# A change to a kernel

A Trainium2 kernel in Tile for eight cores. Each change is traced through the code before it is run; then its result is given, and at the end why.

## The inputs

From the reference program:

~~~python
D_MODEL = 1024
BATCH = 1
SEQ = 2048
DEPTH = 1
CHUNK = 64
D_MIX = D_MODEL
HEAD_DIM = 64
N_HEADS_A = 8
N_HEADS_B = 8
D_A = N_HEADS_A * HEAD_DIM
D_B = N_HEADS_B * HEAD_DIM
SG_BLOCK = 128
Q_BLOCK = 128
D_FF = 2816
CONV_W = 3
EPS = 1e-6
D_IN = 2 * D_A + 3 * D_B + N_HEADS_B
kernel_name = "hymba_gmlp_fox_convffn"
_drawn_inputs = setup_float32
def setup_float32(seed: int = 0) -> dict:
    key = jax.random.key(0)
    ks = jax.random.split(key, 14)
    L = DEPTH
    nrm = jax.random.normal
    return {
        "x": nrm(ks[0], (BATCH, SEQ, D_MODEL), jnp.float32),
        "norm_mix_g": 1.0 + 0.02 * nrm(ks[1], (L, D_MODEL), jnp.float32),
        "w_in": nrm(ks[2], (L, D_MODEL, D_IN), jnp.float32) * D_MODEL ** -0.5,
        "f_bias": 3.0 + 0.5 * nrm(ks[3], (L, N_HEADS_B), jnp.float32),
        "sg_ln_g": 1.0 + 0.02 * nrm(ks[4], (L, N_HEADS_A, HEAD_DIM), jnp.float32),
        "sg_w": nrm(ks[5], (L, N_HEADS_A, SG_BLOCK, SG_BLOCK), jnp.float32) * SG_BLOCK ** -0.5,
        "sg_b": 1.0 + 0.1 * nrm(ks[6], (L, N_HEADS_A, SG_BLOCK), jnp.float32),
        "w_out": nrm(ks[7], (L, D_MIX, D_MODEL), jnp.float32) * D_MIX ** -0.5,
        "norm_ffn_g": 1.0 + 0.02 * nrm(ks[8], (L, D_MODEL), jnp.float32),
        "w_up": nrm(ks[9], (L, D_MODEL, 2 * D_FF), jnp.float32) * D_MODEL ** -0.5,
        "w_conv": nrm(ks[10], (L, CONV_W, 2 * D_FF), jnp.float32) * CONV_W ** -0.5,
        "b_conv": 0.02 * nrm(ks[11], (L, 2 * D_FF), jnp.float32),
        "w_down": nrm(ks[12], (L, D_FF, D_MODEL), jnp.float32) * D_FF ** -0.5,
        "norm_final_g": 1.0 + 0.02 * nrm(ks[13], (D_MODEL,), jnp.float32),
    }
def setup_float32(seed=0):
    import zlib
    import numpy as np
    out = dict(_drawn_inputs(seed))
    spreads = {}
    factors = {'norm_mix_g': 3.347,
     'sg_ln_g': 7.966,
     'norm_ffn_g': 12.255,
     'b_conv': 24.799,
     'norm_final_g': 20.645,
     'sg_b': 2.865}
    for name, (base, spread) in spreads.items():
        noise = np.random.default_rng([zlib.crc32(name.encode()), seed]).standard_normal(out[name].shape)
        drawn = base * np.exp(spread * noise) if base else spread * noise
        out[name] = __import__('jax').numpy.asarray(drawn.astype(out[name].dtype))
    for name, factor in factors.items():
        out[name] = (out[name] * factor).astype(out[name].dtype)
    return out
def setup_inputs():
    return {k: jnp.asarray(v).astype(jnp.bfloat16) for k, v in setup_float32(0).items()}
~~~

## The kernel

This version passes the check below.

~~~python
import numpy as np
import concourse.bass as bass
from concourse import mybir
from concourse.kernels.custom_comms.operand import get_peer_info
from concourse.libnrt import PhysicalAddress, logical_to_physical_core_id
BF = mybir.dt.bfloat16
F32 = mybir.dt.float32
AF = mybir.ActivationFunctionType
ALU = mybir.AluOpType
AX = mybir.AxisListType
NEG = -1.0e30
EPS = 1e-6
GROUPS = [list(range(8))]
NJ = 22
HC = 24
def input_shard_spec():
    return {"x": (None, ("core_a", "core_b", "hbm"), None)}
def kernel(tc, ins, outs):
    ET = mybir.EngineType
    with tc.manual_schedule(engines={ET.PE, ET.Activation, ET.DVE, ET.SP}):
        _kernel(tc, ins, outs)
def _kernel(tc, ins, outs):
    nc = tc.nc
    out = outs[0]
    V, S, P, T = nc.vector, nc.scalar, nc.gpsimd, nc.tensor
    SYNC = mybir.DependencyInfo(mybir.DependencyClass.Sync, mybir.DependencyReason.DATA)
    def gate(dma, on):
        tc.add_manual_dep(dma.ins, on.ins.name, SYNC, reason="pace the weight loads")
    cpool_cm = tc.sbuf_pool(name="const", bufs=1)
    cpool = cpool_cm.__enter__()
    big_cm = tc.sbuf_pool(name="big", bufs=1)
    big = big_cm.__enter__()
    WO, LATE, X2 = 45056, 45056 + 16384, 45056 + 16384 + 24576
    xs = cpool.tile([128, 2, 1024], BF, name="xs")
    ident = cpool.tile([128, 128], BF, name="ident")
    mask_ts = cpool.tile([128, 128], BF, name="mask_ts")
    mask_st = cpool.tile([128, 128], BF, name="mask_st")
    w_out = big.tile([128, 8, 1024], BF, name="w_out", offset=WO)
    o_last = big.tile([128, 4, 7, 256], BF, name="o_last", offset=WO)
    w_up = [cpool.tile([128, 8, 2, 256], BF, name=f"w_up{c}") for c in range(8)]
    w_up += [big.tile([128, 8, 2, 256], BF, name=f"w_up{c}", offset=LATE + 8192 * (c - 8)) for c in range(8, 11)]
    x2 = big.tile([128, 2, 1024], F32, name="x2", offset=X2)
    prm_a = cpool.tile([128, 24], F32, name="prm_a")
    prm_b = cpool.tile([128, 88], F32, name="prm_b")
    prm_c = cpool.tile([128, 88], F32, name="prm_c")
    gfin = cpool.tile([128, 1024], BF, name="gfin")
    eps = cpool.tile([128, 1], F32, name="eps")
    mhalf = cpool.tile([128, 1], F32, name="mhalf")
    hm = [[cpool.tile([128, 4, 130], BF, name=f"hm{m}{h}") for h in range(2)] for m in range(2)]
    halo_s = cpool.tile([128, 16], BF, name="halo_s")
    halo_r = cpool.tile([128, 9, 16], BF, name="halo_r")
    w_vf = big.tile([128, 8, 520], BF, name="w_vf", offset=0)
    w_qk = [big.tile([128, 8, 512], BF, name=f"w_qk{w}", offset=8320 + 8192 * w) for w in range(2)]
    w_ua = [big.tile([128, 8, 512], BF, name=f"w_ua{w}", offset=8320 + 16384 + 8192 * w) for w in range(2)]
    PT = [big.tile([128, n * 512], BF, name=f"PT{n}", offset=o)
          for n, o in ((1, 31744), (2, 29696), (3, 26624), (4, 35840), (5, 21504), (6, 15360), (7, 8192), (8, 0))]
    w_dn = [big.tile([128, 2, 1024], BF, name=f"w_dn{c}", offset=4096 * c) for c in range(11)]
    r8 = lambda ap: ap.rearrange("(k p) -> k p", p=128)
    prm_in_a = cpool.tile([24, 128], BF, name="prm_in_a")
    fb = cpool.tile([128, 8], BF, name="fb")
    nc.scalar.dma_start(out=prm_in_a[0:8, :], in_=r8(ins["norm_mix_g"][0]))
    nc.scalar.dma_start(out=fb[:], in_=ins["f_bias"][0].partition_broadcast(128))
    for m in range(2):
        nc.sync.dma_start(out=xs[:, m, :], in_=ins["x"][0, m * 128:(m + 1) * 128, :])
    w_in = ins["w_in"][0].rearrange("(k p) c -> p k c", p=128)
    for h in range(2):
        nc.sync.dma_start(out=w_vf[:, 4 * h:4 * h + 4, :], in_=w_in[:, 4 * h:4 * h + 4, 2048:2568])
    for w in range(2):
        nc.sync.dma_start(out=w_qk[w][:], in_=w_in[:, :, 1024 + 512 * w:1536 + 512 * w])
    for w in (1, 0):
        nc.sync.dma_start(out=w_ua[w][:], in_=w_in[:, :, 512 * w:512 * w + 512])
    pp_cm = tc.psum_pool(name="ps", bufs=1)
    pp = pp_cm.__enter__()
    turn = {"n": 0, "A": 0, "B": 0, "mod": 3}
    def bank(b, name, dt=F32, n=1):
        turn["n"] += 1
        return pp.tile([128, (512 if dt == F32 else 1024) * n], dt, name=f"{name}_{turn['n']}", offset=2048 * b)
    with tc.sbuf_pool(name="st1", bufs=1) as sp:
        def ps_1(name, dt=F32):
            turn["A"] += 1
            return bank((turn["A"] - 1) % turn["mod"], name, dt)
        def ps_2(name, dt=F32):
            turn["B"] += 1
            return bank(3 + 2 * ((turn["B"] - 1) % 2), name, dt, 2)
        def ps_t(name, dt=F32):
            return bank(7, name, dt)
        prm_in_b = sp.tile([88, 128], BF, name="prm_in_b")
        prm_in_c = sp.tile([88, 128], BF, name="prm_in_c")
        sel = sp.tile([128, 2], F32, name="sel")
        ones = sp.tile([128, 128], F32, name="ones")
        negtri = sp.tile([128, 128], F32, name="negtri")
        negone = sp.tile([128, 128], F32, name="negone")
        lng = big.tile([128, 512], BF, name="lng", offset=LATE + 20544)
        sgw = big.tile([128, 8, 128], BF, name="sgw", offset=LATE + 21568)
        S.preload_act_table_set("natural_log_exp_and_others")
        warm = sp.tile([128, 512], BF, name="warm")
        V.memset(ones[:], 1.0)
        V.memset(warm[:], 0.0)
        V.memset(negone[:], -1.0)
        V.memset(eps[:], EPS)
        sel_np = np.zeros((128, 2), np.float32)
        for r0, nr in ((0, 24), (64, 3)):
            sel_np[r0:r0 + nr, 0] = -1.0 * (np.arange(nr) % 3 >= 1)
            sel_np[r0:r0 + nr, 1] = -1.0 * (np.arange(nr) % 3 == 2)
        P.dma_start(out=sel[:], in_=nc.inline_tensor(sel_np, name="sel_tab")[:, :])
        P.affine_select(out=ident[:], in_=ones[:], pattern=[[-1, 128]], compare_op=ALU.is_equal, fill=0.0, base=0,
                        channel_multiplier=1)
        P.affine_select(out=negtri[:], in_=negone[:], pattern=[[1, 128]], compare_op=ALU.is_ge, fill=0.0, base=0,
                        channel_multiplier=-1)
        wps0 = ps_t("warm_ps")
        def warm_up(n):
            for _ in range(n):
                T.matmul(wps0[:, 0:512], lhsT=warm[:, 0:128], rhs=warm[:], start=True, stop=True)
        warm_up(8)
        nc.sync.dma_start(out=lng[:], in_=ins["sg_ln_g"][0].rearrange("h d -> (h d)").partition_broadcast(128))
        nc.sync.dma_start(out=prm_in_b[0:44, :], in_=r8(ins["w_conv"][0, 0]))
        nc.sync.dma_start(out=prm_in_b[44:88, :], in_=r8(ins["w_conv"][0, 1]))
        nc.sync.dma_start(out=prm_in_c[0:44, :], in_=r8(ins["w_conv"][0, 2]))
        nc.sync.dma_start(out=prm_in_c[44:88, :], in_=r8(ins["b_conv"][0]))
        qT = big.tile([128, 2048], BF, name="qT", offset=LATE)
        kT = big.tile([128, 2048], BF, name="kT", offset=LATE + 4096)
        vr = big.tile([128, 16, 65], BF, name="vr", offset=LATE + 8192)
        q_snd = big.tile([64, 8, 256], BF, name="q_snd", offset=LATE + 10272)
        k_snd = big.tile([64, 8, 256], BF, name="k_snd", offset=LATE + 14368)
        c_snd = sp.tile([24, 256], BF, name="c_snd")
        v_snd = big.tile([128, 8, 2, 65], BF, name="v_snd", offset=LATE + 18464)
        pair = lambda x: float(np.array([x * 0x10001], np.uint32).view(np.float32)[0])
        one2, mone2 = pair(0x3F80), pair(0xBF80)
        P.memset(kT[64:128, :].bitcast(F32), 0.0)
        P.memset(qT[64:128, :].bitcast(F32), 0.0)
        P.memset(qT[64:70, :].bitcast(F32), one2)
        P.memset(kT[96:97, :].bitcast(F32), mone2)
        P.memset(v_snd[:, :, :, 64:65], 1.0)
        zeros = sp.tile([128, 128], BF, name="zeros")
        V.memset(zeros[:], 0.0)
        V.memset(mhalf[:], -0.5)
        V.memset(halo_r[:, 0, :], 0.0)
        P.affine_select(out=mask_ts[:], in_=zeros[:], pattern=[[-1, 128]], compare_op=ALU.is_ge, fill=NEG, base=0,
                        channel_multiplier=1)
        P.affine_select(out=mask_st[:], in_=zeros[:], pattern=[[1, 128]], compare_op=ALU.is_ge, fill=NEG, base=0,
                        channel_multiplier=-1)
        P.dma_start(out=sgw[:], in_=ins["sg_w"][0].rearrange("h t s -> t h s"))
        P.dma_start(out=prm_in_a[8:16, :], in_=r8(ins["norm_ffn_g"][0]))
        P.dma_start(out=prm_in_a[16:24, :], in_=ins["sg_b"][0])
        junk = sp.tile([128, 1024], BF, name="junk")
        ss = sp.tile([128, 2], F32, name="ss")
        rs = sp.tile([128, 2], F32, name="rs")
        xn = sp.tile([128, 2, 1024], BF, name="xn")
        hT = sp.tile([128, 8, 256], BF, name="hT")
        tpa = ps_1("tpa", BF)
        T.transpose(tpa[:, 0:8], prm_in_a[0:8, :], ident[0:8, 0:8])
        ssb = sp.tile([128, 2], F32, name="ssb")
        def squares(m, c):
            S.activation(out=junk[:, 0:c], in_=xs[:, m, 0:c], func=AF.Square, accum_out=ss[:, m:m + 1])
            V.tensor_tensor_reduce(out=xn[:, m, c:1024], in0=xs[:, m, c:1024], in1=xs[:, m, c:1024], scale=1.0 / 1024,
                                   scalar=EPS, op0=ALU.mult, op1=ALU.add, accum_out=ssb[:, m:m + 1])
        def rstd(m):
            S.activation(out=rs[:, m:m + 1], in_=ss[:, m:m + 1], func=AF.Ln, bias=ssb[:, m:m + 1], scale=1.0 / 1024)
            S.activation(out=rs[:, m:m + 1], in_=rs[:, m:m + 1], func=AF.Exp, scale=-0.5)
        tps = []
        def turned(m):
            tps.append(ps_2("tpx", BF))
            for k in range(8):
                T.transpose(tps[m][:, k * 128:(k + 1) * 128], xn[:, m, k * 128:(k + 1) * 128], ident[:])
        def to_hT(m, k0, k1):
            V.tensor_tensor(
                out=hT[:, k0:k1, m * 128:m * 128 + 128],
                in0=tps[m][:, 128 * k0:128 * k1].rearrange("p (k t) -> p k t", k=k1 - k0),
                in1=prm_a[:, k0:k1].unsqueeze(2).to_broadcast([128, k1 - k0, 128]),
                op=ALU.mult,
            )
        squares(0, 512)
        rstd(0)
        squares(1, 768)
        for h in range(2):
            V.tensor_scalar(out=xn[:, 0, 512 * h:512 * h + 512], in0=xs[:, 0, 512 * h:512 * h + 512], scalar1=rs[:, 0:1],
                            scalar2=None, op0=ALU.mult)
        V.tensor_copy(out=prm_a[:, 0:8], in_=tpa[:, 0:8])
        turned(0)
        rstd(1)
        S.activation(out=xn[:, 1, :], in_=xs[:, 1, :], func=AF.Copy, scale=rs[:, 1:2])
        warm_up(2)
        for k in range(0, 8, 2):
            to_hT(0, k, k + 2)
        ls = sp.tile([128, 2, 8], F32, name="ls")
        fa = sp.tile([128, 2, 8], F32, name="fa")
        fe = sp.tile([128, 2, 8], F32, name="fe")
        fps = ps_1("fps")
        vps = ps_2("vps")
        for m in range(2):
            for k in range(8):
                T.matmul(vps[:, m * 512:(m + 1) * 512], lhsT=hT[:, k, m * 128:(m + 1) * 128], rhs=w_vf[:, k, 0:512],
                         start=(k == 0), stop=(k == 7))
                if m == 0 and k == 3:
                    turned(1)
                    to_hT(1, 0, 4)
                    for x in range(4, 8):
                        S.activation(out=hT[:, x, 128:256], in_=tps[1][:, x * 128:(x + 1) * 128], func=AF.Copy,
                                     scale=prm_a[:, x:x + 1])
            for k in range(8):
                T.matmul(fps[:, m * 8:m * 8 + 8], lhsT=hT[:, k, m * 128:(m + 1) * 128], rhs=w_vf[:, k, 512:520],
                         start=(k == 0), stop=(k == 7))
        V.tensor_tensor(out=fa[:], in0=fps[:, 0:16].rearrange("p (m h) -> p m h", m=2),
                        in1=fb[:].unsqueeze(1).to_broadcast([128, 2, 8]), op=ALU.add)
        S.activation(out=fe[:], in_=fa[:], func=AF.Abs)
        S.activation(out=fe[:], in_=fe[:], func=AF.Exp, scale=-1.0)
        S.activation(out=fe[:], in_=fe[:], func=AF.Ln, bias=1.0)
        V.scalar_tensor_tensor(out=ls[:], in0=fa[:], scalar=0.0, in1=fe[:], op0=ALU.min, op1=ALU.subtract)
        ls3 = sp.tile([128, 2, 8, 3], F32, name="ls3")
        for m in range(2):
            for e in range(2):
                V.tensor_copy(out=ls3[:, m, 4 * e:4 * e + 4, :],
                              in_=ls[:, m, :].rearrange("p (c e) -> p c e", e=2)[:, :, e].unsqueeze(2).to_broadcast([128, 4, 3]))
        for m in range(2):
            for e in range(2):
                S.copy(out=v_snd[:, 4 * e:4 * e + 4, m, 0:64],
                       in_=vps[:, m * 512:(m + 1) * 512].rearrange("p (c e d) -> p e c d", e=2, d=64)[:, e])
        ch = sp.tile([24, 256], BF, name="ch")
        cm = sp.tile([24, 256], BF, name="cm")
        r1 = sp.tile([24, 256], F32, name="r1")
        def decay():
            cps = ps_1("cps")
            l0 = ls3[:, 0].rearrange("p h a -> p (h a)")
            l1 = ls3[:, 1].rearrange("p h a -> p (h a)")
            T.matmul(cps[0:24, 0:128], lhsT=l0, rhs=negtri[:], start=True, stop=True)
            T.matmul(cps[0:24, 128:256], lhsT=l0, rhs=negone[:], start=True, stop=False)
            T.matmul(cps[0:24, 128:256], lhsT=l1, rhs=negtri[:], start=False, stop=True)
            V.tensor_copy(out=ch[:], in_=cps[0:24, 0:256])
            V.scalar_tensor_tensor(out=r1[:], in0=ch[:], scalar=sel[0:24, 0:1], in1=cps[0:24, 0:256], op0=ALU.mult, op1=ALU.add)
            V.tensor_copy(out=cm[:], in_=r1[:])
            V.scalar_tensor_tensor(out=c_snd[:], in0=cm[:], scalar=sel[0:24, 1:2], in1=r1[:], op0=ALU.mult, op1=ALU.add)
        for w, snd in ((0, q_snd), (1, k_snd)):
            scl = 0.125 if w == 0 else 1.0
            for cp in range(2):
                ps = ps_1("qkps")
                for c in range(2):
                    for k in range(8):
                        T.matmul(ps[:, c * 256:(c + 1) * 256],
                                 lhsT=w_qk[w][:, k, (2 * cp + c) * 128:(2 * cp + c + 1) * 128],
                                 rhs=hT[:, k, :], start=(k == 0), stop=(k == 7))
                for e in range(2):
                    src = ps[64 * e:64 * e + 64, :].rearrange("p (c t) -> p c t", c=2)
                    dst = snd[:, 4 * e + 2 * cp:4 * e + 2 * cp + 2, :]
                    if cp == 0:
                        S.activation(out=dst, in_=src, func=AF.Copy, scale=scl)
                    else:
                        V.tensor_scalar(out=dst, in0=src, scalar1=scl, scalar2=None, op0=ALU.mult)
                if w == 0 and cp == 0:
                    decay()
        with tc.collective(replica_groups=GROUPS, shared_outs=[qT[0:64, :], kT[0:64, :], kT[67:70, :], vr[:]], sems=3) as cc:
            s_c, s_qk, s_v = cc.sems
            n_c = cc.remote_dma_broadcast_einops(
                kT[67:70, :].rearrange("p (r t) -> p r t", r=8), c_snd[:], remote_sem=s_c, rearrange="R (S a) t -> S a R t")
            nv = cc.remote_dma_broadcast_einops(
                vr[:].rearrange("p (r m) d -> p r (m d)", r=8), v_snd[:].rearrange("p s m d -> p s (m d)"),
                remote_sem=s_v, rearrange="R p S f -> S p R f")
            n = cc.remote_dma_broadcast_einops(
                qT[0:64, :].rearrange("p (r t) -> p r t", r=8), q_snd[:], remote_sem=s_qk, rearrange="R p S f -> S p R f")
            n += cc.remote_dma_broadcast_einops(
                kT[0:64, :].rearrange("p (r t) -> p r t", r=8), k_snd[:], remote_sem=s_qk, rearrange="R p S f -> S p R f")
            cc.wait_inc(s_c, n_c, acquire=[kT[67:70, :]])
            cc.wait_inc(s_qk, n, acquire=[qT[0:64, :], kT[0:64, :]])
            cc.wait_inc(s_v, nv, acquire=[vr[:]])
        nmz = sp.tile([128, 16, 98], BF, name="nmz")
        P.memset(nmz[:].rearrange("p i c -> p (i c)").bitcast(F32), 0.0)
        u = sp.tile([128, 2, 512], BF, name="u")
        va = big.tile([128, 2, 512], F32, name="va", offset=X2)
        cen = big.tile([128, 2, 512], F32, name="cen", offset=X2 + 4096)
        vn = sp.tile([128, 2, 512], BF, name="vn")
        ua_ps = {}
        def ua(half, dst, m, k0=0, k1=8):
            if k0 == 0:
                ua_ps[half, m] = ps_2("uaps")
            ps = ua_ps[half, m]
            for k in range(k0, k1):
                T.matmul(ps[:, 0:512], lhsT=hT[:, k, m * 128:(m + 1) * 128], rhs=w_ua[half][:, k, :],
                         start=(k == 0), stop=(k == 7))
            if k1 == 8:
                S.activation(out=dst[:, m, :], in_=ps[:, 0:512], func=AF.Gelu)
        hv = lambda t: t[:].rearrange("p m (h d) -> p (m h) d", d=64)
        mu = sp.tile([128, 16], F32, name="mu")
        var = sp.tile([128, 16], F32, name="var")
        wT = sp.tile([128, 8, 128], BF, name="wT")
        pre = sp.tile([128, 8], F32, name="pre")
        tot = sp.tile([128, 8], F32, name="tot")
        selr = sp.tile([128, 128], F32, name="selr")
        oh = sp.tile([128, 8], BF, name="oh")
        om = sp.tile([128, 8], BF, name="om")
        o1 = sp.tile([128, 8], F32, name="o1")
        ol2 = sp.tile([128, 8, 2], BF, name="ol2")
        P.memset(pre[:], 0.0)
        P.memset(selr[64:70, :], 1.0)
        P.memset(selr[64:67, :], 0.0)
        def offsets():
            V.tensor_copy(out=tot[64:70, :], in_=kT[64:70, :].rearrange("p (r t) -> p r t", r=8)[:, :, 255])
            V.tensor_tensor_scan(out=pre[64:70, 1:8], data0=ones[64:70, 0:7], data1=tot[64:70, 0:7], initial=0.0,
                                 op0=ALU.mult, op1=ALU.add)
            ops = ps_1("ops")
            T.matmul(ops[:, 0:8], lhsT=selr[64:70, :], rhs=pre[64:70, :], start=True, stop=True)
            r3 = slice(64, 67)
            V.tensor_copy(out=oh[r3, :], in_=ops[r3, 0:8])
            V.scalar_tensor_tensor(out=o1[r3, :], in0=oh[r3, :], scalar=sel[r3, 0:1], in1=ops[r3, 0:8], op0=ALU.mult, op1=ALU.add)
            V.tensor_copy(out=om[r3, :], in_=o1[r3, :])
            for e in range(2):
                V.scalar_tensor_tensor(out=ol2[r3, :, e], in0=om[r3, :], scalar=sel[r3, 1:2], in1=o1[r3, :],
                                       op0=ALU.mult, op1=ALU.add)
            V.tensor_copy(out=kT[r3, :].bitcast(F32).rearrange("p (r t) -> p r t", r=8),
                          in_=ol2[r3].rearrange("p r e -> p (r e)").bitcast(F32).unsqueeze(2).to_broadcast([3, 8, 128]))
        part = big.tile([128, 16, 32], F32, name="part", offset=33792)
        def head_sums(dst):
            src, w = hv(va), 32
            while w > 1:
                P.tensor_tensor(out=part[:, :, 0:w], in0=src[:, :, 0:w], in1=src[:, :, w:2 * w], op=ALU.add)
                src, w = part, w // 2
            P.tensor_tensor(out=dst[:], in0=part[:, :, 0], in1=part[:, :, 1], op=ALU.add)
        ua(1, va, 0)
        offsets()
        ua(1, va, 1)
        def conv_prm():
            tpb = ps_1("tpb", BF)
            T.transpose(tpb[:, 0:88], prm_in_b[:], ident[0:88, 0:88])
            T.transpose(tpb[:, 128:216], prm_in_c[:], ident[0:88, 0:88])
            T.transpose(tpb[:, 256:280], prm_in_a[:], ident[0:24, 0:24])
            V.tensor_copy(out=prm_a[:, 8:24], in_=tpb[:, 264:280])
            V.tensor_copy(out=prm_b[:], in_=tpb[:, 0:88])
            V.tensor_copy(out=prm_c[:], in_=tpb[:, 128:216])
        conv_prm()
        def sg_cen():
            head_sums(mu)
            P.tensor_scalar(out=mu[:], in0=mu[:], scalar1=1.0 / 64, scalar2=None, op0=ALU.mult)
            P.tensor_tensor(out=hv(cen), in0=hv(va), in1=mu[:].unsqueeze(2).to_broadcast([128, 16, 64]), op=ALU.subtract)
        def sg_sq():
            P.tensor_tensor(out=va[:], in0=cen[:], in1=cen[:], op=ALU.mult)
        def sg_gain(x):
            m, c = x // 2, slice(256 * (x % 2), 256 * (x % 2) + 256)
            P.tensor_tensor(out=cen[:, m, c], in0=cen[:, m, c], in1=lng[:, c], op=ALU.mult)
        def sg_var():
            head_sums(var)
        def sg_vn():
            S.activation(out=var[:], in_=var[:], func=AF.Ln, bias=eps[:], scale=1.0 / 64)
            S.activation(out=var[:], in_=var[:], func=AF.Exp, scale=-0.5)
            P.tensor_tensor(out=hv(vn), in0=hv(cen), in1=var[:].unsqueeze(2).to_broadcast([128, 16, 64]), op=ALU.mult)
        def sg_wT():
            tpw = ps_t("tpw", BF)
            for h in range(8):
                T.transpose(tpw[:, h * 128:(h + 1) * 128], sgw[:, h, :], ident[:])
            S.copy(out=wT[:].rearrange("p h t -> p (h t)"), in_=tpw[:])
            P.memset(wT[64:128, :, 0:64], 0.0)
        o_snd = sp.tile([128, 16, 64], BF, name="o_snd")
        reduces = []
        pm_of, ov_of, rec_of, p2_of = {}, {}, {}, {}
        def p1_chunk(g, i, b0, b1):
            if g not in pm_of:
                pm_of[g] = sp.tile([128, 2, 4], F32, name="pm", tag="pm", bufs=3)
            ps = ps_1("p1")
            n = (b1 - b0) * 128
            diag = b1 == i + 1
            T.matmul(ps[:, 0:n], lhsT=qT[:, i * 128:(i + 1) * 128], rhs=kT[:, b0 * 128:b1 * 128], start=True, stop=not diag)
            if diag:
                T.matmul(ps[:, n - 128:n], lhsT=ident[:], rhs=mask_ts[:], start=False, stop=True)
            r = V.tensor_reduce(out=pm_of[g][:, i % 2, b0 // 4:b0 // 4 + 1], in_=ps[:, 0:n], axis=AX.X, op=ALU.max)
            reduces.append((n, r))
        def p1_max(g):
            V.tensor_reduce(out=nmz[:, 2 * g:2 * g + 2, 96], in_=pm_of[g][:, :, 0:g // 2 + 1], axis=AX.X, op=ALU.max)
        def rowmax(g):
            tr = ps_1("tr")
            for il in range(2):
                T.matmul(tr[0:97, il * 128:il * 128 + 128], lhsT=nmz[:, 2 * g + il, 0:97], rhs=ident[:], start=True, stop=True)
            V.tensor_copy(out=qT[96:97, g * 256:(g + 1) * 256], in_=tr[96:97, 0:256])
        def p2_half(g, c, h, x):
            if h == 0:
                p2_of[g, c] = bank(3 + 2 * x, "p2", n=2)
            ps = p2_of[g, c]
            pt = PT[g]
            q0 = g * 256
            n = 512 * h
            for b in range(4 * c + 2 * h, 4 * c + 2 * h + 2):
                diag = b >= 2 * g
                w = 128 if b == 2 * g + 1 else 256
                T.matmul(ps[:, n:n + w], lhsT=kT[:, b * 128:(b + 1) * 128], rhs=qT[:, q0 + 256 - w:q0 + 256],
                         start=True, stop=not diag)
                if diag:
                    T.matmul(ps[:, n:n + 128], lhsT=ident[:], rhs=mask_st[:], start=False, stop=True)
                n += w
            if h == 1 or 4 * c + 2 == 2 * g + 2:
                S.activation(out=pt[:, c * 1024:c * 1024 + n], in_=ps[:, 0:n], func=AF.Exp)
                return n
            return 0
        in_t = lambda g: g > 3 or g in (0, 2)
        def pv_part(g, il, b0, b1):
            pt = PT[g]
            if g not in ov_of:
                ov_of[g] = bank(7 if in_t(g) else 2, "ov")
            ov = ov_of[g]
            i = 2 * g + il
            for b in range(b0, b1):
                o0 = b * 256 + (il * 128 if b < 2 * g + 1 else 0)
                T.matmul(ov[:, il * 65:il * 65 + 65], lhsT=pt[:, o0:o0 + 128], rhs=vr[:, b, :], start=(b == 0), stop=(b == i))
        def pv_rec(g):
            rec_of[g] = sp.tile([128, 2], F32, name="rec", tag="rec", bufs=2)
            V.reciprocal(out=rec_of[g][:], in_=ov_of[g][:, 0:130].rearrange("p (i d) -> p i d", i=2)[:, :, 64])
        def pv_norm(g):
            V.tensor_tensor(out=o_snd[:, 2 * g:2 * g + 2, :],
                            in0=ov_of[g][:, 0:130].rearrange("p (i d) -> p i d", i=2)[:, :, 0:64],
                            in1=rec_of[g][:].unsqueeze(2).to_broadcast([128, 2, 64]), op=ALU.mult)
        def attention(extra):
            p1 = [(g, i, b0, min(b0 + 4, i + 1)) for g in range(7, -1, -1) for i in (2 * g, 2 * g + 1) for b0 in range(0, i + 1, 4)]
            p2 = [(g, c, h) for g in range(7, -1, -1) for c in range((2 * g + 5) // 4) for h in range(2) if 4 * c + 2 * h < 2 * g + 2]
            pv = [(g, il, b0, min(b0 + 4, 2 * g + il + 1)) for g in range(7, -1, -1) for il in range(2)
                  for b0 in range(0, 2 * g + il + 1, 4)]
            pe = dve = act = pool = 0.0
            a_free, b_free = [0.0, 0.0, 0.0], [0.0, 0.0]
            ready_q, ready_p, normed, ov_at, later = {}, {}, {8: 0.0}, {}, []
            left = lambda lst, g: sum(1 for x in lst if x[0] == g)
            hop = 110
            INF = 1e12
            mixed = []
            fill = extra["fill"]
            trq = []
            while p1 or p2 or pv:
                cand = []
                if p1:
                    cand.append((min(a_free) + hop, 1))
                if trq:
                    cand.append((max(trq[0][1], min(a_free) + hop), 0))
                if p2:
                    g, c, h = p2[0]
                    if h:
                        t = 0.0
                    elif g in ready_q:
                        t = max(ready_q[g], min(b_free) + hop)
                    else:
                        t = INF
                    cand.append((t, 3))
                if pv:
                    g = pv[0][0]
                    if g not in ready_p or (g <= 3 and p1):
                        t = INF
                    elif g > 3:
                        t = max(ready_p[g], normed[g + 1]) if g + 1 in normed else INF
                    else:
                        t = max([ready_p[g]] + [normed[x] for x in (g + 2,) if x in normed and x < 8]) if g == 3 or g + 2 in normed else INF
                    cand.append((t, 2))
                now = [k for t, k in cand if t <= pe]
                if now:
                    k = min(now, key=lambda k: {0: 0, 1: 1, 2: 3, 3: 2 if act < pe + 250 else 4}[k])
                else:
                    t, k = min(cand + [(x[0], 9) for x in later])
                    assert t < INF
                    pe0, pe = pe, max(pe, t)
                for it in sorted([x for x in later if x[0] <= pe], key=lambda x: x[0]):
                    later.remove(it)
                    it[1](it[0])
                if not now and len(mixed) == 3 and fill and turn["mod"] == 2:
                    while fill and pe0 + 263 <= t + 100:
                        fill.pop(0)()
                        pe0 += 263
                    pe = max(pe, pe0)
                if k == 9:
                    continue
                if k == 0:
                    g, _ = trq.pop(0)
                    rowmax(g)
                    pe += 132
                    dve = max(dve, pe + hop) + 335
                    a_free[a_free.index(min(a_free))] = dve
                    ready_q[g] = dve + hop
                elif k == 1:
                    g, i, b0, b1 = p1.pop(0)
                    n = (b1 - b0) * 128
                    pe += n * 0.52 + (66 if b1 == i + 1 else 0)
                    x = a_free.index(min(a_free))
                    dve = max(dve, pe + hop) + 67 + 1.042 * n
                    a_free[x] = dve
                    p1_chunk(g, i, b0, b1)
                    lf = left(p1, g)
                    if not lf:
                        p1_max(g)
                        dve += 80
                        def mix(t, x):
                            nonlocal pe, dve
                            turn["mod"] = 2
                            extra["mix", x]()
                            mixed.append(x)
                            pe = max(pe, t) + (270 if x < 2 else 540)
                            dve = max(dve, pe + hop) + (1100 if x < 2 else 700)
                            if x < 2:
                                later.append((dve + (hop if x else -500), lambda t: mix(t, x + 1)))
                        trq.append((g, dve + hop))
                        if g == 0:
                            later.append((dve + hop, lambda t: mix(t, 0)))
                    if (g, lf) in extra:
                        tp, ta, td = extra[g, lf]()
                        pe += tp
                        if td:
                            dve = max(dve, pe + hop) + td
                        if ta:
                            act = max(act, pe + hop) + ta
                elif k == 3:
                    g, c, h = p2.pop(0)
                    if h == 0:
                        bx = b_free.index(min(b_free))
                        b_free[bx] = INF
                    n = p2_half(g, c, h, bx)
                    pe += (2 * 133) if 4 * c + 2 * h < 2 * g else 4 * 66 + 66
                    if n:
                        act = max(act, pe + hop) + 52 + n / 1.2
                        b_free[bx] = act
                    if not left(p2, g):
                        ready_p[g] = act + hop
                else:
                    g, il, b0, b1 = pv.pop(0)
                    if g == 3:
                        ov_at[g] = 2
                        a_free[2] = INF
                    pv_part(g, il, b0, b1)
                    pe += (b1 - b0) * 34
                    if not left(pv, g):
                        def rec(t, g=g):
                            nonlocal dve
                            pv_rec(g)
                            dve = max(dve, t) + 77
                            later.append((dve + hop, lambda t, g=g: norm(t, g)))
                        def norm(t, g):
                            nonlocal dve
                            pv_norm(g)
                            dve = max(dve, t) + 205
                            normed[g] = dve + hop
                        later.append((pe + hop, rec))
            while later:
                it = min(later, key=lambda x: x[0])
                later.remove(it)
                it[1](it[0])
            for f in fill:
                f()
        outa = sp.tile([128, 2, 512], BF, name="outa")
        mix_s = sp.tile([128, 2, 4, 128], BF, name="mix_s")
        mix_o = [sp.tile([128, 4, 128], BF, name=f"mix_o{m}") for m in range(2)]
        wps = {}
        def proj(m, nn, k0, k1):
            c = slice(nn * 512, nn * 512 + 512)
            for k in range(k0, k1):
                T.matmul(wps[m, nn][:], lhsT=mix_s[:, m, k, :] if k < 4 else mix_o[m][:, k - 4, :], rhs=w_out[:, k, c],
                         start=False, stop=(k == 7))
        def pre(m, nn, k):
            if k < 0:
                if (m, nn) == (1, 0):
                    load_early()
                wps[m, nn] = bank((3, 0)[m] + nn, "wps")
                T.matmul(wps[m, nn][:], lhsT=ident[:], rhs=xs[:, m, nn * 512:nn * 512 + 512], start=True, stop=False)
            else:
                proj(m, nn, k, k + 1)
        def sg_mix(hh):
            mx = ps_1("mx")
            for h in range(4):
                T.matmul(mx[:, h * 128:(h + 1) * 128], lhsT=wT[:, 4 * hh + h, :],
                         rhs=vn[:, :, 64 * (4 * hh + h):64 * (4 * hh + h) + 64], start=True, stop=True)
            for h4 in range(4):
                h = 4 * hh + h4
                V.scalar_tensor_tensor(
                    out=outa[:, :, 64 * h:64 * h + 64], in0=mx[:, h4 * 128:(h4 + 1) * 128].rearrange("p (m d) -> p m d", m=2),
                    scalar=prm_a[:, 16 + h:17 + h], in1=u[:, :, 64 * h:64 * h + 64], op0=ALU.add, op1=ALU.mult)
        def sg_out():
            tp = ps_1("tpo", BF)
            for m in range(2):
                for k in range(4):
                    T.transpose(tp[:, m * 512 + k * 128:m * 512 + (k + 1) * 128], outa[:, m, k * 128:(k + 1) * 128], ident[:])
            for m in range(2):
                V.tensor_copy(out=mix_s[:, m].rearrange("p k t -> p (k t)"), in_=tp[:, m * 512:m * 512 + 512])
        def ex(f, pe_cost, act_cost, dve_cost=0):
            f()
            return pe_cost, act_cost, dve_cost
        def u_part(x):
            ua(0, u, x // 4, 2 * (x % 4), 2 * (x % 4) + 2)
            if x == 7:
                S.preload_act_table_set("natural_log_exp_and_others")
        extra = {(7, 7 - x): lambda x=x: ex(lambda: u_part(x), 530, (0, 0, 0, 478, 0, 0, 0, 478 + 1283)[x]) for x in range(8)}
        sg_cen()
        extra[6, 4] = lambda: ex(sg_sq, 0, 0)
        for x, at in enumerate(((6, 3), (6, 2), (6, 1), (6, 0))):
            extra[at] = lambda x=x: ex(lambda: sg_gain(x), 0, 0)
        extra[6, 6] = lambda: ex(sg_wT, 530, 904)
        extra[5, 5] = lambda: ex(sg_var, 0, 0)
        extra[4, 3] = lambda: ex(sg_vn, 0, 450)
        extra["mix", 0] = lambda: sg_mix(0)
        extra["mix", 1] = lambda: sg_mix(1)
        extra["mix", 2] = lambda: sg_out()
        up_g = ins["w_up"][0].rearrange("(k p) (a c) -> p k a c", p=128, a=2)
        dn = ins["w_down"][0].rearrange("(j p) c -> p j c", p=128)
        wo = ins["w_out"][0].rearrange("(k p) c -> p k c", p=128)
        early = [(w_out[:, 2 * h:2 * h + 2, :], wo[:, 2 * h:2 * h + 2, :]) for h in range(2)]
        wb = ins["w_out"][0, 512:1024, :].rearrange("(j s e d) c -> e s d j c", s=2, e=2, d=64)
        early += [(w_out[64 * s2:64 * s2 + 64, 4 + 2 * e:6 + 2 * e, :], wb[e, s2]) for e in range(2) for s2 in range(2)]
        ups = [[(w_up[c][:, :, a, :], up_g[:, :, a, 256 * c:256 * c + 256]) for a in range(2)] for c in range(11)]
        n_early = 5
        for c in range(n_early):
            early += ups[c]
        def load_early():
            total = sum(cst for cst, _ in reduces)
            acc, marks = 0, []
            for cst, r in reduces:
                marks.append((acc / total, r))
                acc += cst
            for li, (dst, src) in enumerate(early):
                d = nc.sync.dma_start(out=dst, in_=src)
                gate(d, [r for f, r in marks if f <= 0.85 * li / len(early)][-1])
        extra["fill"] = [lambda nn=nn, k=k: pre(1, nn, k) for nn in range(2) for k in range(-1, 4)]
        attention(extra)
        S.preload_act_table_set("silu_and_others")
        o_rcv = sp.tile([128, 2, 8, 64], BF, name="o_rcv")
        with tc.collective(replica_groups=GROUPS, shared_outs=[o_rcv[:]], sems=1) as cc:
            (s_o,) = cc.sems
            n = cc.remote_dma_broadcast_einops(
                o_rcv[:], o_snd[:].rearrange("p (s m) d -> p s m d", s=8), remote_sem=s_o, rearrange="R p S m d -> S p m R d")
            cc.wait_inc(s_o, n, acquire=[o_rcv[:]])
        ss2 = [[sp.tile([128, 1], F32, name=f"ss2{m}{h}") for h in range(2)] for m in range(2)]
        rs2 = [sp.tile([128, 1], F32, name=f"rs2{m}") for m in range(2)]
        gffn = sp.tile([128, 512], BF, name="gffn")
        P.dma_start(out=gffn[:], in_=ins["norm_ffn_g"][0, 0:512].partition_broadcast(128))
        xm = [[big.tile([128, 512], BF, name=f"xm{m}{h}", offset=40960 + 1024 * (2 * m + h)) for h in range(2)] for m in range(2)]
        tph = {}
        def square(m, nn):
            S.activation(out=junk[:, 0:512], in_=wps[m, nn][:], func=AF.Square, scale=1.0 / 32, accum_out=ss2[m][nn][:])
            if nn == 0:
                P.tensor_scalar(out=ss2[m][0][:], in0=ss2[m][0][:], scalar1=EPS, scalar2=None, op0=ALU.add)
            else:
                P.tensor_tensor(out=ss2[m][0][:], in0=ss2[m][0][:], in1=ss2[m][1][:], op=ALU.add)
                P.tensor_tensor(out=rs2[m][:], in0=ss2[m][0][:], in1=mhalf[:, 0:1], op=ALU.pow)
        def normed(m):
            V.scalar_tensor_tensor(out=xm[m][0][:], in0=wps[m, 0][:], scalar=rs2[m][:, 0:1], in1=gffn[:], op0=ALU.mult, op1=ALU.mult)
            S.activation(out=xm[m][1][:], in_=wps[m, 1][:], func=AF.Copy, scale=rs2[m][:, 0:1])
        def flip(m, halves=(0, 1)):
            for h in halves:
                if m == 0:
                    tph[0, h] = bank(5, "tph0", BF) if h == 0 else tph[0, 0][:, 512:1024]
                else:
                    tph[1, h] = bank((2, 7)[h], "tph1", BF)
                for k in range(4):
                    T.transpose(tph[m, h][:, k * 128:(k + 1) * 128], xm[m][h][:, k * 128:(k + 1) * 128], ident[:])
        def gained(m):
            S.copy(out=hm[m][0][:, :, 2:130], in_=tph[m, 0][:, 0:512].rearrange("p (k t) -> p k t", k=4))
            V.tensor_tensor(out=hm[m][1][:, :, 2:130], in0=tph[m, 1][:, 0:512].rearrange("p (k t) -> p k t", k=4),
                            in1=prm_a[:, 12:16].unsqueeze(2).to_broadcast([128, 4, 128]), op=ALU.mult)
        rest = [lambda nn=nn, k=k: pre(0, nn, k) for nn in range(2) for k in range(-1, 4)]
        rest.pop(0)()
        tpo = [bank((6, 5)[m], "tpo2", BF) for m in range(2)]
        for m in (1, 0):
            for k in range(4):
                T.transpose(tpo[m][:, k * 128:(k + 1) * 128], o_rcv[:, m, 2 * k:2 * k + 2, :].rearrange("p r d -> p (r d)"), ident[:])
        arrive = V.tensor_copy(out=mix_o[1][:].rearrange("p k t -> p (k t)"), in_=tpo[1][:, 0:512])
        S.copy(out=mix_o[0][:].rearrange("p k t -> p (k t)"), in_=tpo[0][:, 0:512])
        rest.pop(0)()
        rest.pop(0)()
        for nn in range(2):
            proj(1, nn, 4, 8)
        square(1, 0)
        square(1, 1)
        for f in rest[0:2]:
            f()
        proj(0, 0, 4, 8)
        square(0, 0)
        normed(1)
        for f in rest[2:]:
            f()
        flip(1)
        proj(0, 1, 4, 8)
        gained(1)
        square(0, 1)
        for nn in range(2):
            V.tensor_copy(out=x2[:, 1, nn * 512:nn * 512 + 512], in_=wps[1, nn][:])
        normed(0)
        for nn in range(2):
            S.copy(out=x2[:, 0, nn * 512:nn * 512 + 512], in_=wps[0, nn][:])
        for h in range(2):
            P.tensor_copy(out=halo_s[:, 8 * h:8 * h + 8].rearrange("p (k t) -> p k t", k=4), in_=hm[1][h][:, :, 128:130])
        with tc.collective(replica_groups=GROUPS, shared_outs=[halo_r[:]], sems=1) as cc:
            (s_h,) = cc.sems
            n = cc.remote_dma_broadcast_einops(halo_r[:, 1:9, :], halo_s[:], remote_sem=s_h, repeat="R p f -> S p R f")
            cc.wait_inc(s_h, n, acquire=[halo_r[:]])
        dns = [(w_dn[c][:], dn[:, 2 * c:2 * c + 2, :]) for c in range(11)]
        nc.sync.dma_start(out=gfin[:], in_=ins["norm_final_g"][:].partition_broadcast(128))
        late = dns[0:4]
        for c in range(n_early, 11):
            late += ups[c] + ([dns[c - 1]] if c - 1 >= 4 else [])
        late.append(dns[10])
        for li, (dst, src) in enumerate(late):
            d = nc.sync.dma_start(out=dst, in_=src)
            if li == 0:
                gate(d, arrive)
    pid = nc.vector.partition_id()
    pid_sp = nc.sync.partition_id()
    def to_first(cc, pieces):
        for arm in tc.SwitchCoreId([mybir.EngineType.Pool]):
            rank = arm.logical % 8
            core = lambda r: PhysicalAddress.from_phys(
                logical_to_physical_core_id(arm.logical - rank + r, arm.node_id_4), node_id=arm.node_id_4)
            if rank:
                info = get_peer_info(arm.pa, core(0))
                for sem, dst, src in pieces:
                    cc.remote_dma(dst[:, rank - 1, :], src, remote_sem=sem, pid=info.peer_pid,
                                  routing_id=info.peer_routing_id, dma_engine_mask=info.peer_dma_mask)
            else:
                total = sum(bin(get_peer_info(core(r), core(0)).peer_dma_mask).count("1") for r in range(1, 8))
                cc.wait_entry_barrier(synchronizes=[dst for _, dst, _ in pieces])
                for sem, dst, _ in pieces:
                    cc.wait_inc(sem, total, acquire=[dst])
    with tc.sbuf_pool(name="ffn", bufs=1, reuse_waits="tile") as fp:
        accs = {}
        acts = {}
        def up_mm(ps, m, j, a, c0, c1):
            for k in range(8):
                T.matmul(ps[:, c0:c1], lhsT=w_up[j // 2][:, k, a, (j % 2) * 128:(j % 2) * 128 + 128],
                         rhs=hm[m][k // 4][:, k % 4, c0:c1], start=(k == 0), stop=(k == 7))
        def up_one(m, j, a, c0, pss):
            if m and j % 4 > 1:
                pss.append(pss[0][:, 256:512] if a else bank((6, 5)[j % 4 - 2], "up"))
            else:
                pss.append(bank((2, 7, 0, 1)[2 * (j % 2) + a], "up"))
            up_mm(pss[a], m, j, a, c0, 130)
        def up_all(m, j, c0):
            pss = []
            for a in range(2):
                up_one(m, j, a, c0, pss)
            return pss
        def up(m, j, pss, prev):
            ys, zs = [], []
            for a in range(2):
                c = a * NJ + j
                y = fp.tile([128, 128], F32, name=f"y{a}", tag=f"y{a}", bufs=3)
                S.activation(out=y[:], in_=pss[a][:, 2:130], func=AF.Identity, bias=prm_c[:, 44 + c:45 + c], scale=prm_c[:, c:c + 1])
                ys.append(y)
            if prev is not None:
                gate_up(*prev)
            for a in range(2):
                c = a * NJ + j
                V.scalar_tensor_tensor(out=ys[a][:], in0=pss[a][:, 1:129], scalar=prm_b[:, 44 + c:45 + c], in1=ys[a][:],
                                       op0=ALU.mult, op1=ALU.add)
            for a in range(2):
                c = a * NJ + j
                z = fp.tile([128, 128], BF if a else F32, name=f"z{a}", tag=f"z{a}", bufs=3)
                V.scalar_tensor_tensor(out=z[:], in0=pss[a][:, 0:128], scalar=prm_b[:, c:c + 1], in1=ys[a][:], op0=ALU.mult, op1=ALU.add)
                zs.append(z)
            return zs
        def gate_up(m, j, zs):
            sg = fp.tile([128, 128], BF, name="sg", tag="sg", bufs=3)
            S.activation(out=sg[:], in_=zs[0][:], func=AF.Silu)
            at = fp.tile([128, 128], BF, name="at", tag="at", bufs=18)
            P.tensor_tensor(out=at[:], in0=sg[:], in1=zs[1][:], op=ALU.mult)
            acts[m, j] = at
        def down(m, j, part):
            c0, n, b = ((0, 512, 5 - 2 * m), (512, 512, 6 - 2 * m), (512, 256, 6), (768, 256, 3))[part]
            if j == 0:
                accs[m, part] = bank(b, "acc")
            T.matmul(accs[m, part][:, 0:n], lhsT=acts[m, j][:], rhs=w_dn[j // 2][:, j % 2, c0:c0 + n],
                     start=(j == 0), stop=(j == NJ - 1))
        def finish(m):
            x3 = fp.tile([128, 1024], F32, name="x3", tag="x3", bufs=1)
            jk = fp.tile([128, 1024], BF, name="jk", tag="jk", bufs=1)
            sf = fp.tile([128, 4], F32, name="sf", tag="sf", bufs=2)
            sm = fp.tile([128, 1], F32, name="sm", tag="sm", bufs=2)
            y = fp.tile([128, 1024], BF, name="yo", tag="yo", bufs=2)
            o3 = out[0].rearrange("(r m p) c -> m p r c", m=2, p=128)[m]
            def add(c):
                i = c.start // 256
                acc, c0 = (accs[m, i // 2], 512 * (i // 2)) if m or i < 2 else (accs[0, i], 256 * i)
                V.tensor_tensor(out=x3[:, c], in0=acc[:, c.start - c0:c.stop - c0], in1=x2[:, m, c], op=ALU.add)
            def square(i, c):
                S.activation(out=jk[:, c], in_=x3[:, c], func=AF.Square, scale=1.0 / 32, accum_out=sf[:, i:i + 1])
            def bias():
                P.tensor_scalar(out=sf[:, 0:1], in0=sf[:, 0:1], scalar1=EPS, scalar2=None, op0=ALU.add)
            def scale(n):
                for i in range(1, n):
                    P.tensor_tensor(out=sf[:, 0:1], in0=sf[:, 0:1], in1=sf[:, i:i + 1], op=ALU.add)
                P.tensor_tensor(out=sm[:], in0=sf[:, 0:1], in1=mhalf[:, 0:1], op=ALU.pow)
            q = lambda i: slice(256 * i, 256 * i + 256)
            if m == 0:
                xg = fp.tile([128, 1024], F32, name="xg")
                gained = lambda eng, c: eng.tensor_tensor(out=xg[:, c], in0=x3[:, c], in1=gfin[:, c], op=ALU.mult)
                for i in range(4):
                    add(q(i))
                    square(i, q(i))
                    if i == 0:
                        gained(P, q(0))
                        bias()
                    elif i == 2:
                        gained(P, q(2))
                for i in (1, 3):
                    gained(V, q(i))
                scale(4)
                for i in (0, 2, 1, 3):
                    if i == 2:
                        S.activation(out=y[:, q(i)], in_=xg[:, q(i)], func=AF.Copy, scale=sm[:, 0:1])
                    else:
                        V.tensor_scalar(out=y[:, q(i)], in0=xg[:, q(i)], scalar1=sm[:, 0:1], scalar2=None, op0=ALU.mult)
                pieces = [(0, 0, 64), (0, 64, 128), (1, 0, 128), (2, 0, 128), (3, 0, 64), (3, 64, 128)]
                to_first(fcc, [(fcc.sems[n], o_last[p0:p1, i], y[p0:p1, q(i)]) for n, (i, p0, p1) in enumerate(pieces)])
                with tc.If(pid_sp == 0):
                    nc.sync.dma_start(out=o3[:, 0, :], in_=y[:])
                    for i, p0, p1 in pieces:
                        nc.sync.dma_start(out=o3[p0:p1, 1:8, q(i)], in_=o_last[p0:p1, i])
                return
            def gain(i):
                P.tensor_tensor(out=x3[:, q(i)], in0=x3[:, q(i)], in1=gfin[:, q(i)], op=ALU.mult)
            def mul(i):
                P.tensor_scalar(out=y[:, q(i)], in0=x3[:, q(i)], scalar1=sm[:, 0:1], scalar2=None, op0=ALU.mult)
            def send():
                to_first(fcc, [(fcc.sems[6], o_first[:], y[:])])
                with tc.If(pid_sp == 0):
                    nc.sync.dma_start(out=o3[:, 0, :], in_=y[:])
                    nc.sync.dma_start(out=o3[:, 1:8, :], in_=o_first[:])
            pcs = [lambda: add(q(0))] + [lambda i=i: (add(q(i)), square(i - 1, q(i - 1)), gain(i - 1)) for i in range(1, 4)]
            pcs += [lambda: (square(3, q(3)), gain(3), bias()), lambda: scale(4)]
            return pcs + [lambda i=i: mul(i) for i in range(4)] + [send]
        def halo():
            for h in range(2):
                V.tensor_copy(out=hm[0][h][:, :, 0:2],
                              in_=halo_r[:, :, 8 * h:8 * h + 8].rearrange("p r f -> p r f")[:, bass.ds(pid, 1), :].rearrange("p r (k t) -> p (r k) t", k=4))
        def edge():
            e = bank(3, "edge")
            for h in range(2):
                for k in range(4):
                    T.matmul(e[:, 8 * h + 2 * k:8 * h + 2 * k + 2], lhsT=xm[0][h][:, k * 128:(k + 1) * 128], rhs=ident[:, 126:128],
                             start=True, stop=True)
            S.copy(out=hm[1][0][:, :, 0:2], in_=e[:, 0:8].rearrange("p (k t) -> p k t", k=4))
            V.tensor_tensor(out=hm[1][1][:, :, 0:2], in0=e[:, 8:16].rearrange("p (k t) -> p k t", k=4),
                            in1=prm_a[:, 12:16].unsqueeze(2).to_broadcast([128, 4, 2]), op=ALU.mult)
        o_first = fp.tile([128, 7, 1024], BF, name="o_first")
        fcc_cm = tc.collective(replica_groups=GROUPS, shared_outs=[o_last[:], o_first[:]], sems=7)
        fcc = fcc_cm.__enter__()
        steps = [(m, j) for m in (1, 0) for j in range(NJ)]
        pend, done = [], False
        nd, nq, prev = 0, 0, None
        for x, (m, j) in enumerate(steps):
            if x == NJ - 6:
                halo()
            if x == 0:
                pss = [up_all(1, jj, HC) for jj in range(3)] + [[]]
                up_one(1, 3, 0, HC, pss[3])
                edge()
                up_one(1, 3, 1, HC, pss[3])
                for jj in range(4):
                    for a in range(2):
                        up_mm(pss[jj][a], 1, jj, a, 0, HC)
            zs = up(m, j, pss[x] if x < 4 else up_all(m, j, 0), prev)
            while nd <= x - max(4, 3 + x // 11):
                m_, j_ = steps[nd]
                for part in (0, 1) if m_ else (0, 2):
                    down(m_, j_, part)
                nd += 1
            if x >= NJ + 10:
                for _ in range(2):
                    if nq < nd - NJ:
                        down(0, nq, 3)
                        nq += 1
            prev = (m, j, zs)
            if x == 9:
                flip(0)
                gained(0)
            if nd >= NJ and not done:
                done = True
                pend = finish(1)
            if pend:
                pend.pop(0)()
        gate_up(*prev)
        for part, j in [(0, j) for j in range(nd - NJ, NJ - 1)] + [(3, j) for j in range(nq, nd - NJ)]:
            down(0, j, part)
        for j in range(nd - NJ, nd - NJ + 3):
            down(0, j, 2)
        down(0, NJ - 1, 0)
        for part, j0 in ((2, nd - NJ + 3), (3, max(nq, nd - NJ))):
            for j in range(j0, NJ):
                down(0, j, part)
        finish(0)
        fcc_cm.__exit__(None, None, None)
    pp_cm.__exit__(None, None, None)
    big_cm.__exit__(None, None, None)
    cpool_cm.__exit__(None, None, None)
~~~

## The check

Each version is built for the chip and then run in the instruction-level simulator with its race detector on. The run must end, and the outputs must be finite and agree with the reference within bounds. A version can fail by a data race, a semaphore race, a deadlock, NaN or inf, wrong values, a read of memory that it has not written, or a refusal by the build. The simulator fills memory that was never written with NaN and refuses most reads of bytes that still belong to an earlier tile. Tile gives a tile its slot at its first write; tiles of one tag take their slots in the order in which the code first writes them, while other ready work may be reordered; a deadlock over slots is found when the kernel is built.

## Change 1, to the kernel above

~~~diff
--- before.py
+++ after.py
@@ -159,13 +159,14 @@
             S.activation(out=rs[:, m:m + 1], in_=rs[:, m:m + 1], func=AF.Exp, scale=-0.5)
         tps = []
         def turned(m):
-            tps.append(ps_2("tpx", BF))
+            turn["B"] += 1
+            tps.append([bank(3 + 2 * m + h, "tpx", BF) for h in range(2)])
             for k in range(8):
-                T.transpose(tps[m][:, k * 128:(k + 1) * 128], xn[:, m, k * 128:(k + 1) * 128], ident[:])
+                T.transpose(tps[m][k // 4][:, k % 4 * 128:k % 4 * 128 + 128], xn[:, m, k * 128:(k + 1) * 128], ident[:])
         def to_hT(m, k0, k1):
             V.tensor_tensor(
                 out=hT[:, k0:k1, m * 128:m * 128 + 128],
-                in0=tps[m][:, 128 * k0:128 * k1].rearrange("p (k t) -> p k t", k=k1 - k0),
+                in0=tps[m][k0 // 4][:, 128 * (k0 % 4):128 * (k0 % 4 + k1 - k0)].rearrange("p (k t) -> p k t", k=k1 - k0),
                 in1=prm_a[:, k0:k1].unsqueeze(2).to_broadcast([128, k1 - k0, 128]),
                 op=ALU.mult,
             )
@@ -195,7 +196,7 @@
                     turned(1)
                     to_hT(1, 0, 4)
                     for x in range(4, 8):
-                        S.activation(out=hT[:, x, 128:256], in_=tps[1][:, x * 128:(x + 1) * 128], func=AF.Copy,
+                        S.activation(out=hT[:, x, 128:256], in_=tps[1][1][:, x % 4 * 128:x % 4 * 128 + 128], func=AF.Copy,
                                      scale=prm_a[:, x:x + 1])
             for k in range(8):
                 T.matmul(fps[:, m * 8:m * 8 + 8], lhsT=hT[:, k, m * 128:(m + 1) * 128], rhs=w_vf[:, k, 512:520],
@@ -782,9 +783,7 @@
                     if i == 0:
                         gained(P, q(0))
                         bias()
-                    elif i == 2:
-                        gained(P, q(2))
-                for i in (1, 3):
+                for i in range(1, 4):
                     gained(V, q(i))
                 scale(4)
                 for i in (0, 2, 1, 3):
~~~

### Trace

1. The diff, hunk by hunk.
 - `turned(m)`: `ps_2("tpx", BF)` (one two-bank tile, its base picked by `turn["B"]`) becomes `turn["B"] += 1` plus two one-bank tiles at `bank(3 + 2 * m + h, "tpx", BF)`. The transposes now index `tps[m][k // 4]` at columns `k % 4 * 128`.
 - `to_hT`: `in0` reads `tps[m][k0 // 4]` at `128 * (k0 % 4)`.
 - The ACT loop over `x` in 4..7 reads `tps[1][1]` at `x % 4 * 128`.
 - `finish(0)`: `gained(P, q(2))` is removed, and the Vector loop becomes `range(1, 4)`. It touches `xg`, `x3` and `gfin`.

2. Shapes and indices in `turned`. `bank` with BF and n=1 gives [128, 1024] in BF, which is 2048 bytes, or one bank. For k=0 the write is `tps[m][0][:, 0:128]`; for k=3 it is `[:, 384:512]`; for k=4 it is `tps[m][1][:, 0:128]`; for k=7 it is `tps[m][1][:, 384:512]`. Every width is 128 and starts on a 4-byte boundary, so the PE transpose of 2-byte elements pairs cleanly. The output is BF from a BF `xn`. These indices hold.

3. Reads in `to_hT`. The calls for m=0 use k0 = 0, 2, 4, 6 with two blocks each: half 0 columns 0:256 and 256:512, then half 1 columns 0:256 and 256:512. For m=1, `to_hT(1, 0, 4)` reads half 0 columns 0:512. The ACT loop takes x=4 at `tps[1][1][:, 0:128]` through x=7 at 384:512. Each read names columns that a transpose writes. No call crosses a half, so `k0 // 4` is right.

4. The count in `turn["B"]`. It starts at 0. `turned(0)` makes it 1. `vps = ps_2("vps")` makes it 2, so the base is `3 + 2 * ((2 - 1) % 2)` = 5 with n=2: banks 5 and 6. `turned(1)` makes it 3. The first `ua(1, va, 0)` makes it 4, base 5. The parity for later `ps_2` callers is as before the change.

5. Which banks does each `tpx` take? For m=0 the old base was `3 + 2 * (0 % 2)` = 3, and the new tiles sit in banks 3 and 4. For m=1 the old count was 3, giving base `3 + 2 * (2 % 2)` = 3 again, since `tps[1]` reused the space of `tps[0]`. The new expression gives `3 + 2 * 1 + h`: banks 5 and 6. Those are the banks that step 4 gave to `vps`.

6. Is `vps` live at that moment? The loop is `for m in range(2): for k in range(8): T.matmul(vps[:, m * 512:(m + 1) * 512], ... start=(k == 0), stop=(k == 7))`. Inside it stands `if m == 0 and k == 3: turned(1)`. At that point k = 0, 1, 2, 3 of m=0 have been issued into columns 0:512, which is bank 5. Still to come on `vps` are k = 4..7 of m=0 into bank 5, all eight of m=1 into bank 6, and the `S.copy(out=v_snd..., in_=vps[...])` reads. The new `tpx` for h=0 falls on an open accumulation group.

7. What happens at the first write of that tile? The first `T.transpose(tps[1][0][:, 0:128], ...)` claims bank 5, which belongs to `vps`. A tile's release depends on all of its accessors, and `vps` has accessors later in the code: the matmuls for k = 4..7 and m=1, and the copies to `v_snd`. So the transpose needs the end of `vps`.

8. Can those later accessors run before the transpose? The kernel is under `tc.manual_schedule(engines={ET.PE, ET.Activation, ET.DVE, ET.SP})`, so PE keeps the written order: transpose first, then the matmul for k=4. The Trainium skill says that MATMULs on TensorE start and complete in program order and only LDWEIGHTS is pulled ahead. The k=4 matmul therefore stands behind the transpose. The transpose waits for the release of `vps`, which waits for the k=4 matmul: a cycle.

9. Could data dependences break the cycle another way? The m=1 matmuls also read `hT[:, k, 128:256]`, which `to_hT(1, 0, 4)` and the ACT loop write out of `tps[1]`. So the last uses of `vps` need the `tpx` data too, whatever the engine order. The cycle closes a second time through data.

10. Had the tile been let in without a wait, what then? The Trainium skill says that a PE transpose of 2-byte elements never accumulates and clears the bank's bits like `first_mm`. The partial sum of k = 0..3 in bank 5 would be overwritten, and k = 4..7 would overwrite instead of add where bits are clear. `v_snd` would hold wrong values for m=0. There is no reading under which bank 5 serves both.

11. Banks 3 and 4 for m=0. Nothing else holds them: `wps0` is in bank 7, `tpa` in bank 0, `fps` in bank 1. This half of the hunk is sound.

12. `finish(0)`. `add(q(2))` writes `x3[:, 512:768]` on Vector, and the gain now follows on Vector after the loop, so the dependence is tracked on the same tile. `xg` q(2) is read by `S.activation(out=y[:, q(2)], in_=xg[:, q(2)], ...)` after `scale(4)`. The writer is `gained(V, q(2))`, earlier in the code. The operands are F32 and BF in SBUF, legal for Vector. `gained(P, q(0))` remains for i=0, so all four quarters of `xg` are written.

13. Weighing. The one fault is `bank(3 + 2 * m + h, ...)` for m=1 landing on `vps` in banks 5 and 6 in the middle of its accumulation. It is certain, independent of timing. By the release rule it shows as a cycle over the slot, found while the kernel is built, before any value is computed. A less likely outcome is that the overlap is admitted and shows as clobbered values or a foreign tile's bytes. The forecast is a deadlock.

Verdict before the run: it deadlocks (chance of passing: 3 in 100).

### Result

The version deadlocked.

~~~text
concourse.bass_interp.DeadlockException: Deadlock detected!
Tile tpx_7_275 (needed by I-277, InstMatmult from kernel.py::165) is waiting for a slot of tag 'offset=10240 bytes=2048 bufs=1 align_bytes=32' of pool 'ps' (bufs=1); live tiles on the bytes of that tag's free slots: vps_6_270.
If tiles on the same bytes must be live at the same time, give one of them other bytes, for example with offset= or a larger ring window.
Core 0, ins I-278, InstMatmult from kernel.py::165 deadlocked waiting for instruction I-277, InstMatmult from kernel.py::165 to start in instruction I-278
Core 0, ins I-279, InstMatmult from kernel.py::165 deadlocked waiting for instruction I-277, InstMatmult from kernel.py::165 to start in instruction I-279
Core 0, ins I-283, InstMatmult from kernel.py::165 deadlocked waiting for instruction I-282, InstMatmult from kernels/tile_own_4
~~~

## Trying a fix

Steps 4 to 8 found this: `tpx_7_275` at offset 10240 is bank 5, `vps_6_270` is live there, and I-277 is the first transpose of `turned(1)`. The repair keeps both `tpx` halves off banks 5 and 6, as the old code did.

~~~diff
--- before.py
+++ after.py
@@ -161,5 +161,5 @@
         def turned(m):
             turn["B"] += 1
-            tps.append([bank(3 + 2 * m + h, "tpx", BF) for h in range(2)])
+            tps.append([bank(3 + h, "tpx", BF) for h in range(2)])
             for k in range(8):
                 T.transpose(tps[m][k // 4][:, k % 4 * 128:k % 4 * 128 + 128], xn[:, m, k * 128:(k + 1) * 128], ident[:])
~~~

Both calls now use banks 3 and 4. The second pair waits only for the four `to_hT(0, ...)` reads, already written before on Vector, and those need only finished transposes, so no cycle remains. `vps` keeps banks 5 and 6 and the count `turn["B"]` is unchanged. The remaining risk is a fault hidden behind the deadlock, such as in `finish(0)`, where `gained(V, q(2))` has tracked operands; that risk is small. Chance of passing: 94 in 100.

The patched version passed the check.

The run confirms that banks 3 and 4 serve both `tpx` pairs without a deadlock; the patched version was not run on a chip. The four `to_hT(0, ...)` reads need more than the finished transposes: they also read `prm_a[:, 0:8]`, which is copied from `tpa` earlier in the code, so still no cycle arises. The patch cures the fault for the check and adds no order that the passing kernel lacked. It gives up the separate banks for `m = 1`, and keeps the one-bank halves and the `finish(0)` edit, which no run tested alone.

## Why change 1 failed

The rule that decides the case is in the message: tiles on the same bytes cannot be live together, so a tile's first write waits for the last use of the tile before it. Before the change `ps_2` protected these lines: its third draw returned the bytes of `tps[0]`, whose readers `to_hT(0, ...)` stand earlier in the code and need nothing that `turned(1)` makes.

On a chip. The build stops while the instructions are being ordered, so no program exists and nothing reaches a chip.

The trace in hindsight. The forecast was right, and by the real cause. Steps 4 to 8 decided it, and the message names the tiles that step 7 set against each other. Step 8 rested on `manual_schedule` keeping the written order; the message's I-278 waiting for I-277 agrees with it, and step 9's data path closes the cycle without it. Step 10's overwritten sums were not run. Step 13's doubt, an overlap that is admitted, is settled: it was refused. Step 12 found no fault in `finish(0)`, and the patched version passes with that edit in place.

To carry over. When a rotating bank helper is replaced by fixed offsets, recompute the bank that each old draw returned and compare every new bank with the tiles still open at that point in the code, here an accumulation split around the call.
